# Causal mask of the even layer's prompt attention moved to bf16 operands, and the activation-table preloads around the first norm's roots merged

A Trainium2 kernel in raw Bass, reviewed for correctness before it was run.

## The reference

~~~python
import functools
import jax, jax.numpy as jnp
from jax import lax
import numpy as np
D_MODEL = 1024
BATCH = 1
SEQ = 1024
DEPTH = 2
DEC_BATCH = 8
DEC_SEQ = 8
PAST_LEN = 1024
PAGE_SIZE = 128
N_EVEN = (DEPTH + 1) // 2
N_ODD = DEPTH // 2
H_A = 8
HD_A = 64
W_A = H_A * HD_A
H_B = 8
BW_B = 64
W_B = H_B * BW_B
CONV_B = 4
C_LRU = 8.0
H_C = 8
CW_C = 128
W_C = H_C * CW_C
CHUNK = 128
D_FF = 3 * D_MODEL
CONV_F = 3
Q_BLOCK = 128
EPS = 1e-6
D_IN_EVEN = 3 * W_A + 2 * W_B
kernel_name = "stickbreak_rglru_chunkmlp_convffn_step"
def rmsnorm(x, g):
    xf = x.astype(jnp.float32)
    y = xf * lax.rsqrt(jnp.mean(xf * xf, axis=-1, keepdims=True) + EPS)
    return (y * g.astype(jnp.float32)).astype(x.dtype)
def causal_dwconv(x, buf, w, b):
    width = w.shape[0]
    t = x.shape[1]
    xp = jnp.concatenate([buf.astype(x.dtype), x], axis=1)
    y = b
    for j in range(width):
        y = y + w[j] * xp[:, j:j + t]
    return y, xp[:, xp.shape[1] - (width - 1):]
def sb_attend(q, k, v, bias, q_pos, k_pos):
    z = (jnp.einsum('bqhd,bkhd->bhqk', q, k).astype(jnp.float32) * (HD_A ** -0.5)
         + bias.astype(jnp.float32)[None, :, None, None])
    causal = k_pos[None, :] < q_pos[:, None]
    log_keep = jnp.where(causal, jax.nn.log_sigmoid(-z), 0.0)
    log_after = lax.cumsum(log_keep, axis=3, reverse=True) - log_keep
    w = jnp.where(causal, jnp.exp(jax.nn.log_sigmoid(z) + log_after), 0.0)
    return jnp.einsum('bhqk,bkhd->bqhd', w.astype(v.dtype), v)
def sb_prompt(q, k, v, bias):
    b, t, h, d = q.shape
    nb = t // Q_BLOCK
    qb = jnp.moveaxis(q.reshape(b, nb, Q_BLOCK, h, d), 1, 0)
    qpos = jnp.arange(t, dtype=jnp.int32).reshape(nb, Q_BLOCK)
    kpos = jnp.arange(t, dtype=jnp.int32)
    ob = lax.map(lambda a: sb_attend(a[0], k, v, bias, a[1], kpos), (qb, qpos))
    return jnp.moveaxis(ob, 0, 1).reshape(b, t, h, d)
def sb_cached(q, k, v, bias, k_past, v_past):
    past = k_past.shape[1]
    t = q.shape[1]
    k_all = jnp.concatenate([k_past.astype(k.dtype), k], axis=1)
    v_all = jnp.concatenate([v_past.astype(v.dtype), v], axis=1)
    q_pos = past + jnp.arange(t, dtype=jnp.int32)
    k_pos = jnp.arange(past + t, dtype=jnp.int32)
    return sb_attend(q, k_all, v_all, bias, q_pos, k_pos)
def _lin_combine(prev, nxt):
    a1, b1 = prev
    a2, b2 = nxt
    return a1 * a2, a2 * b1 + b2
def rglru(xc, h0, w_r, b_r, w_i, b_i, lam):
    b, t, _ = xc.shape
    xf = xc.astype(jnp.float32).reshape(b, t, H_B, BW_B)
    r = jax.nn.sigmoid(jnp.einsum('bthc,hcd->bthd', xf, w_r.astype(jnp.float32)) + b_r)
    i = jax.nn.sigmoid(jnp.einsum('bthc,hcd->bthd', xf, w_i.astype(jnp.float32)) + b_i)
    log_a = -C_LRU * r * jax.nn.softplus(-lam.astype(jnp.float32))
    a = jnp.exp(log_a).reshape(b, t, W_B)
    u = (jnp.sqrt(-jnp.expm1(2.0 * log_a)) * (i * xf)).reshape(b, t, W_B)
    u = u.at[:, 0].add(a[:, 0] * h0.astype(jnp.float32))
    _, h = lax.associative_scan(_lin_combine, (a, u), axis=1)
    return h.astype(xc.dtype), h[:, -1].astype(xc.dtype)
def even_mixer(xn, h0, conv_buf, attend, w_in, gq, gk, sb_bias, w_conv, b_conv, w_r, b_r, w_i, b_i, lam, w_out):
    b, t, _ = xn.shape
    proj = xn @ w_in
    q, k, v, xb, gb = jnp.split(proj, [W_A, 2 * W_A, 3 * W_A, 3 * W_A + W_B], axis=-1)
    q = rmsnorm(q.reshape(b, t, H_A, HD_A), gq)
    k = rmsnorm(k.reshape(b, t, H_A, HD_A), gk)
    v = v.reshape(b, t, H_A, HD_A)
    o_a = attend(q, k, v, sb_bias).reshape(b, t, W_A)
    xc, new_buf = causal_dwconv(xb, conv_buf, w_conv, b_conv)
    h, h_last = rglru(xc, h0, w_r, b_r, w_i, b_i, lam)
    o_b = h * jax.nn.gelu(gb)
    out = jnp.concatenate([o_a, o_b], axis=-1) @ w_out
    return out, k, v, h_last, new_buf
def chunk_mix(v, w_s, b_s):
    b, t, h, c = v.shape
    nc = -(-t // CHUNK)
    vp = jnp.pad(v, ((0, 0), (0, nc * CHUNK - t), (0, 0), (0, 0))).reshape(b, nc, CHUNK, h, c)
    w = w_s * jnp.tril(jnp.ones((CHUNK, CHUNK), w_s.dtype))
    o = jnp.einsum('hts,bnshc->bnthc', w, vp) + jnp.swapaxes(b_s, 0, 1)[:, :, None]
    return o.reshape(b, nc * CHUNK, h, c)[:, :t]
def odd_mixer(xn, w_in, gv, w_s, b_s, w_out):
    b, t, _ = xn.shape
    z = jax.nn.gelu(xn @ w_in)
    u, v = jnp.split(z, 2, axis=-1)
    v = rmsnorm(v.reshape(b, t, H_C, CW_C), gv.reshape(H_C, CW_C))
    vm = chunk_mix(v, w_s, b_s).reshape(b, t, W_C)
    return (u * vm) @ w_out, v.reshape(b, t, W_C)
def conv_ffn(xn, buf, w_g, w_u, w_c, b_c, w_d):
    g = xn @ w_g
    gc, new_buf = causal_dwconv(g, buf, w_c, b_c)
    return (jax.nn.gelu(gc) * (xn @ w_u)) @ w_d, new_buf
def setup_inputs(seed: int = 0) -> dict:
    key = jax.random.key(seed)
    ks = iter(jax.random.split(key, 48))
    f32 = jnp.float32
    def nrm(shape, scale):
        return jax.random.normal(next(ks), shape, f32) * scale
    n_pages = PAST_LEN // PAGE_SIZE
    n_used = DEC_BATCH * n_pages
    n_pool = (n_used * 5) // 4
    perm = jax.random.permutation(next(ks), n_pool)
    page_table = perm[:n_used].reshape(DEC_BATCH, n_pages).astype(jnp.int32)
    u = jax.random.uniform(next(ks), (N_EVEN, H_B, BW_B), f32, minval=0.9, maxval=0.999)
    sig = u ** (1.0 / C_LRU)
    lru_lambda = jnp.log(sig) - jnp.log1p(-sig)
    sb_bias = jax.random.uniform(next(ks), (N_EVEN, H_A), f32, minval=-8.0, maxval=-6.0)
    return {
        "x_prompt": nrm((BATCH, SEQ, D_MODEL), 1.0),
        "x_sample": nrm((DEC_BATCH, DEC_SEQ, D_MODEL), 1.0),
        "cache_k": nrm((N_EVEN, n_pool, PAGE_SIZE, H_A, HD_A), 1.0),
        "cache_v": nrm((N_EVEN, n_pool, PAGE_SIZE, H_A, HD_A), 1.0),
        "state_lru_h": nrm((N_EVEN, DEC_BATCH, W_B), 0.5),
        "state_lru_conv": nrm((N_EVEN, DEC_BATCH, CONV_B - 1, W_B), 1.0),
        "state_ffn_conv": nrm((DEPTH, DEC_BATCH, CONV_F - 1, D_FF), 1.0),
        "page_table": page_table,
        "g_mix": 1.0 + nrm((DEPTH, D_MODEL), 0.02),
        "g_ffn": 1.0 + nrm((DEPTH, D_MODEL), 0.02),
        "w_in_even": nrm((N_EVEN, D_MODEL, D_IN_EVEN), D_MODEL ** -0.5),
        "g_q": 1.0 + nrm((N_EVEN, HD_A), 0.02),
        "g_k": 1.0 + nrm((N_EVEN, HD_A), 0.02),
        "sb_bias": sb_bias,
        "w_conv_lru": nrm((N_EVEN, CONV_B, W_B), CONV_B ** -0.5),
        "b_conv_lru": nrm((N_EVEN, W_B), 0.02),
        "w_rgate": nrm((N_EVEN, H_B, BW_B, BW_B), BW_B ** -0.5),
        "b_rgate": nrm((N_EVEN, H_B, BW_B), 0.02),
        "w_igate": nrm((N_EVEN, H_B, BW_B, BW_B), BW_B ** -0.5),
        "b_igate": nrm((N_EVEN, H_B, BW_B), 0.02),
        "lru_lambda": lru_lambda,
        "w_out_even": nrm((N_EVEN, W_A + W_B, D_MODEL), (W_A + W_B) ** -0.5),
        "w_in_odd": nrm((N_ODD, D_MODEL, 2 * W_C), D_MODEL ** -0.5),
        "g_v": 1.0 + nrm((N_ODD, W_C), 0.02),
        "w_spatial": nrm((N_ODD, H_C, CHUNK, CHUNK), CHUNK ** -0.5),
        "b_spatial": 1.0 + nrm((N_ODD, H_C, CHUNK), 0.1),
        "w_out_odd": nrm((N_ODD, W_C, D_MODEL), W_C ** -0.5),
        "w_gate": nrm((DEPTH, D_MODEL, D_FF), D_MODEL ** -0.5),
        "w_up": nrm((DEPTH, D_MODEL, D_FF), D_MODEL ** -0.5),
        "w_ffn_conv": nrm((DEPTH, CONV_F, D_FF), CONV_F ** -0.5),
        "b_ffn_conv": nrm((DEPTH, D_FF), 0.02),
        "w_down": nrm((DEPTH, D_FF, D_MODEL), D_FF ** -0.5),
    }
def reference(x_prompt, x_sample, cache_k, cache_v, state_lru_h, state_lru_conv, state_ffn_conv, page_table,
              g_mix, g_ffn, w_in_even, g_q, g_k, sb_bias, w_conv_lru, b_conv_lru, w_rgate, b_rgate, w_igate, b_igate,
              lru_lambda, w_out_even, w_in_odd, g_v, w_spatial, b_spatial, w_out_odd,
              w_gate, w_up, w_ffn_conv, b_ffn_conv, w_down):
    bp, tp = x_prompt.shape[0], x_prompt.shape[1]
    bs = x_sample.shape[0]
    n_pages = page_table.shape[1]
    past = n_pages * PAGE_SIZE
    yp, ys = x_prompt, x_sample
    h0_p = jnp.zeros((bp, W_B), x_prompt.dtype)
    cbuf_p = jnp.zeros((bp, CONV_B - 1, W_B), x_prompt.dtype)
    fbuf_p = jnp.zeros((bp, CONV_F - 1, D_FF), x_prompt.dtype)
    last_chunk_start = ((tp - 1) // CHUNK) * CHUNK
    kp_l, vp_l, ks_l, vs_l, hp_l, hs_l, cp_l, cs_l = [], [], [], [], [], [], [], []
    chp_l, chs_l, fp_l, fs_l = [], [], [], []
    for l in range(DEPTH):
        if l % 2 == 0:
            e = l // 2
            ev = (w_in_even[e], g_q[e], g_k[e], sb_bias[e], w_conv_lru[e], b_conv_lru[e], w_rgate[e], b_rgate[e],
                  w_igate[e], b_igate[e], lru_lambda[e], w_out_even[e])
            k_past = cache_k[e][page_table].reshape(bs, past, H_A, HD_A)
            v_past = cache_v[e][page_table].reshape(bs, past, H_A, HD_A)
            attend_s = functools.partial(sb_cached, k_past=k_past, v_past=v_past)
            m_p, k_p, v_p, h_p, c_p = even_mixer(rmsnorm(yp, g_mix[l]), h0_p, cbuf_p, sb_prompt, *ev)
            m_s, k_s, v_s, h_s, c_s = even_mixer(rmsnorm(ys, g_mix[l]), state_lru_h[e], state_lru_conv[e],
                                                 attend_s, *ev)
            kp_l.append(k_p); vp_l.append(v_p); ks_l.append(k_s); vs_l.append(v_s)
            hp_l.append(h_p); hs_l.append(h_s); cp_l.append(c_p); cs_l.append(c_s)
        else:
            o = l // 2
            od = (w_in_odd[o], g_v[o], w_spatial[o], b_spatial[o], w_out_odd[o])
            m_p, vr_p = odd_mixer(rmsnorm(yp, g_mix[l]), *od)
            m_s, vr_s = odd_mixer(rmsnorm(ys, g_mix[l]), *od)
            chp_l.append(vr_p[:, last_chunk_start:]); chs_l.append(vr_s)
        yp = yp + m_p
        ys = ys + m_s
        fw = (w_gate[l], w_up[l], w_ffn_conv[l], b_ffn_conv[l], w_down[l])
        f_p, fb_p = conv_ffn(rmsnorm(yp, g_ffn[l]), fbuf_p, *fw)
        f_s, fb_s = conv_ffn(rmsnorm(ys, g_ffn[l]), state_ffn_conv[l], *fw)
        yp = yp + f_p
        ys = ys + f_s
        fp_l.append(fb_p); fs_l.append(fb_s)
    return (yp, ys,
            jnp.stack(kp_l), jnp.stack(vp_l), jnp.stack(ks_l), jnp.stack(vs_l),
            jnp.stack(hp_l), jnp.stack(hs_l), jnp.stack(cp_l), jnp.stack(cs_l),
            jnp.stack(chp_l), jnp.stack(chs_l), jnp.stack(fp_l), jnp.stack(fs_l))
_drawn_inputs = setup_inputs
def setup_inputs(seed=0):
    import zlib
    import numpy as np
    out = dict(_drawn_inputs(seed))
    spreads = {}
    factors = {'g_q': 8.0,
     'g_k': 2.924,
     'sb_bias': 3.824,
     'b_rgate': 8.0,
     'b_igate': 7.991,
     'g_v': 2.86,
     'b_ffn_conv': 3.828}
    for name, (base, spread) in spreads.items():
        noise = np.random.default_rng([zlib.crc32(name.encode()), seed]).standard_normal(out[name].shape)
        drawn = base * np.exp(spread * noise) if base else spread * noise
        out[name] = __import__('jax').numpy.asarray(drawn.astype(out[name].dtype))
    for name, factor in factors.items():
        out[name] = (out[name] * factor).astype(out[name].dtype)
    return out
~~~

## The kernel before

This version passed the check below.

Parts that the change does not touch are left out, as marked.

~~~python
from contextlib import ExitStack
import concourse.bass as bass
from concourse import mybir
F32 = mybir.dt.float32
F32R = mybir.dt.float32r
ACT = mybir.ActivationFunctionType
ALU = mybir.AluOpType
P = 128
D = 1024
KT = D // P
SEQ = 1024
NSEQ, SLEN = 8, 8
NS = NSEQ * SLEN
CH = 364
T = 3 * CH
USED = SEQ + NS
PAGE, PAGES = 128, 8
HD = 64
FF = 3 * D
FT = FF // P
EPS = 1e-6
MASKED = -1.0e30
class Order:
    def __init__(self, eng, sem):
        self.eng, self.sem, self.base, self.k = eng, sem, 0, 0
        self.last = None
    def did(self, inst):
        inst.then_inc(self.sem, 1)
        self.k += 1
        self.last = (self.sem, self.base + self.k)
    def raises(self, inst, sem, value):
        inst.then_inc(sem, 1)
        self.last = (sem, value)
    def after(self):
        self.eng.wait_ge(*self.last)
    def enter(self, i, per):
        self.start, self.per = self.base + self.k, per
        self.base, self.k = self.start + i * per, 0
    def leave(self, trips):
        assert self.k == self.per, (self.k, self.per)
        self.base, self.k = self.start + trips * self.per, 0
class Weights:
    def __init__(self, nc, ctx):
        self.raw = ctx.enter_context(nc.sbuf_tensor("w_raw", [P, 2, D], F32))
        self.hi = ctx.enter_context(nc.sbuf_tensor("w_hi_part", [P, 2, D], F32R))
        self.lo = ctx.enter_context(nc.sbuf_tensor("w_lo_part", [P, 2, D], F32R))
        self.in0 = ctx.enter_context(nc.semaphore("slab_in_even"))
        self.in1 = ctx.enter_context(nc.semaphore("slab_in_odd"))
        self.skew = 0
        self.s_hi = ctx.enter_context(nc.semaphore("slab_hi_ready"))
        self.s_lo = ctx.enter_context(nc.semaphore("slab_lo_ready"))
        self.used = ctx.enter_context(nc.semaphore("slab_used"))
    def load(self, sp, n, par, src):
        sp.wait_ge(self.s_lo, n + 1)
        dst = self.raw[:, par, :]
        if len(src.shape) == 3:
            dst = dst.rearrange("p (k m) -> p k m", k=src.shape[1])
        sp.dma_start(dst, src).then_inc(self.in1 if par else self.in0, 16)
    def split_hi(self, act, n, half, par, free=None, dst=None):
# ... lines 60 to 79 left out
def chunks(buf):
    return buf.rearrange("p (c n) -> p c n", c=3)
def chunk(c):
    return slice(c * CH, min((c + 1) * CH, USED))
def width(c):
    return chunk(c).stop - chunk(c).start
def dense(pe, bank, pairs, x_ready=None):
    last = len(pairs) - 1
    mm = None
    for k, (w_hi, w_lo, x_hi, x_lo) in enumerate(pairs):
        if x_ready:
            x_ready(k)
        for step, (w, x) in enumerate(((w_hi, x_hi), (w_lo, x_hi), (w_hi, x_lo))):
            for c in range(3):
                mm = pe.matmul(bank[:, c, 0:width(c)], w, x[:, chunk(c)],
                               start=(k == 0 and step == 0), stop=(k == last and step == 2))
    return mm
class Core:
    def __init__(self, nc, ctx, dram):
        self.nc, self.dram = nc, dram
        def sb(name, shape, dt=F32):
            return ctx.enter_context(nc.sbuf_tensor(name, shape, dt))
        self.x = sb("x_residual", [P, KT, T])
        self.rb = sb("rms_scale", [P, T])
        self.ident = sb("identity", [P, P])
        self.ones = sb("all_ones", [P, P])
        self.par = sb("params", [P, 76])
        self.w = Weights(nc, ctx)
        self.ps = ctx.enter_context(nc.psum_tensor("psum_all", [P, 8, 512], F32))
        self.bank_a, self.bank_b = self.ps[:, 0:3, :], self.ps[:, 3:6, :]
        self.phase, self.phase_sems = "", []
        self.slabs = 0
    def even_constants(self, ctx):
        def sb(name, shape):
            return ctx.enter_context(self.nc.sbuf_tensor(name, shape, F32))
        self.blk = sb("ones_by_head", [P, P])
        self.unseen = sb("minus_where_key_not_before_query", [P, P])
        self.gate_par = sb("lru_gate_params", [P, 4, 4])
        self.lru_conv0 = sb("lru_conv_state", [P, 4, 24])
        self.lru_h0 = sb("lru_h_state", [P, 4, 8])
        self.bias = sb("stick_bias", [P, 8])
    def sem(self, name):
        self.phase_sems.append(self.nc.alloc_semaphore(name + self.phase))
        return self.phase_sems[-1]
    def free_sems(self):
        self.nc.clear_and_free_semaphores(self.phase_sems)
        self.phase_sems = []
        self.nc.all_engine_barrier()
    def g_mix(self, layer, k):
        return self.par[:, layer * KT + k:layer * KT + k + 1]
    def g_ffn(self, layer, k):
        return self.par[:, 16 + layer * KT + k:16 + layer * KT + k + 1]
def square_slab(weight, col):
    return weight.rearrange("(k p) n -> p k n", p=P)[:, :, bass.ds(col, P)]
class Load:
    def __init__(self, core, xs, prow, crow, hrow, sm):
        self.core, self.xs, self.prow, self.crow, self.hrow, self.sm = core, xs, prow, crow, hrow, sm
        def sem(name):
            return core.sem(name + "_load")
        self.x_in = [sem(f"x_rows_in{t}") for t in range(9)]
        (self.small_in, self.const_ready, self.tr_done, self.masks_ready, self.act_copied, self.dve_copied,
         self.small_tr, self.small_copied, self.dve_step, self.exp_ready, self.pad_ready) = (sem(n) for n in (
             "params_in", "const_ready", "transposed", "masks_ready", "act_copied", "dve_copied", "small_transposed",
             "small_copied", "dve_step", "exp_ready", "pad_ready"))
        self.groups = [(t, g) for t in range(9) for g in range(2)]
    def x_rows(self, eng, t):
        dr, xs = self.core.dram, self.xs
        if t < 8:
            eng.dma_start(xs[:, t, :], dr["x_prompt"][0].rearrange("(t p) n -> t p n", p=P)[t]
                          ).then_inc(self.x_in[t], 16)
# ... lines 150 to 158 left out
    def small_rows(self, pool):
        dr, prow, small_in = self.core.dram, self.prow, self.small_in
        rows = [(0, "g_mix"), (16, "g_ffn"), (32, "b_conv_lru"), (36, "w_conv_lru"), (64, "g_v"), (60, "lru_lambda")]
        for at, name in rows:
            a = dr[name].rearrange("a b -> (a b)") if name != "w_conv_lru" and name != "lru_lambda" else \
                (dr[name].rearrange("a b c -> (a b c)"))
            n = a.shape[0] // P
            pool.dma_start(prow[at:at + n, :], a.rearrange("(r c) -> r c", c=P)).then_inc(small_in, 16)
        for at, name in ((52, "b_rgate"), (56, "b_igate")):
# ... lines 168 to 175 left out
    def gpsimd(self, pool):
        core, w, const_ready, masks_ready = self.core, self.core.w, self.const_ready, self.masks_ready
        pool.sem_inc(w.s_lo, 2)
        pool.memset(core.ident[:, :], 0.0).then_inc(const_ready, 1)
        pool.memset(core.ones[:, :], 1.0).then_inc(const_ready, 1)
        pool.memset(core.blk[:, :], 0.0).then_inc(const_ready, 1)
        pool.wait_ge(const_ready, 3)
        pool.affine_select(out=core.ident[:, :], in_=core.ident[:, :], compare_op=ALU.not_equal, fill=1.0,
                           base=0, pattern=[[-1, P]], channel_multiplier=1).then_inc(const_ready, 1)
        self.small_rows(pool)
        pool.memset(core.unseen[:, :], 0.0).then_inc(masks_ready, 1)
        pool.wait_ge(masks_ready, 1)
        pool.affine_select(out=core.unseen[:, :], in_=core.unseen[:, :], compare_op=ALU.is_gt, fill=MASKED,
                           base=0, pattern=[[-1, P]], channel_multiplier=1).then_inc(masks_ready, 1)
        pool.wait_ge(masks_ready, 2)
# ... lines 191 to 197 left out
    def tensor(self, pe):
# ... lines 199 to 201 left out
        for n, (t, g) in enumerate(self.groups):
# ... lines 203 to 207 left out
            for q in range(4):
                k = 4 * g + q
                mm = pe.transpose(core.ps[:, n % 6, q * P:q * P + rows], xs[0:rows, t, k * P:(k + 1) * P],
                                  core.ident[0:rows, 0:rows])
            mm.then_inc(self.tr_done, 1)
            if n == 15:
                self.small(pe)
    def small(self, pe):
        core = self.core
        pe.wait_ge(self.small_in, 16 * 15)
        pe.transpose(core.ps[:, 6, 0:74], self.prow[:, :], core.ident[0:74, 0:74])
        for q in range(4):
            pe.transpose(core.ps[:, 6, 80 + 24 * q:104 + 24 * q], self.crow[:, q * P:(q + 1) * P],
                         core.ident[0:24, 0:24])
            mm = pe.transpose(core.ps[:, 6, 176 + 8 * q:184 + 8 * q], self.hrow[:, q * P:(q + 1) * P],
                              core.ident[0:8, 0:8])
        mm.then_inc(self.small_tr, 1)
    def copy_group(self, eng, copy, n, done):
# ... lines 226 to 242 left out
    def columns_ready(self, act, k):
        if k == 4:
            act.wait_ge(self.dve_copied, 9)
    def exp_act(self, act):
        act.wait_ge(self.dve_step, 2)
        act.activation(self.sm[:, 2, :], self.sm[:, 1, :], ACT.Exp, scale=-1.0).then_inc(self.exp_ready, 1)
# ... lines 249 to 296 left out
class Norm:
    def __init__(self, core, ctx, tag, act_hi, act_lo, sums, squares, gain):
        self.core, self.hi, self.lo, self.sums, self.sq, self.gain = core, act_hi, act_lo, sums, squares, gain
        def sem(name):
            return core.sem(name + tag)
        self.s_hi, self.s_lo, self.s_sq = sem("xn_hi"), sem("xn_lo"), sem("squares")
        self.s_sum, self.s_mm, self.s_root, self.s_rb = sem("sq_sums"), sem("sum_mm"), sem("roots"), sem("rb_ready")
    def split_act(self, act, before):
        for k in range(KT):
            before(k)
            act.activation(self.hi[:, k, :], self.core.x[:, k, :], ACT.Copy,
                           scale=self.gain(k)).then_inc(self.s_hi, 1)
    def squares_act(self, act):
        for k in range(KT):
            if k >= 3:
                act.wait_ge(self.s_sum, k - 2)
            dst = self.sums[:, :] if k == 0 else self.sq[k % 2]
            act.activation(dst, self.core.x[:, k, :], ACT.Square).then_inc(self.s_sq, 1)
    def split_dve(self, dve):
        for k in range(KT):
            dve.wait_ge(self.s_hi, k + 1)
            dve.scalar_tensor_tensor(self.lo[:, k, :], self.core.x[:, k, :], self.gain(k),
                                     self.hi[:, k, :].bitcast(F32), ALU.mult, ALU.subtract).then_inc(self.s_lo, 1)
    def sums_dve(self, dve):
        for k in range(1, KT):
            dve.wait_ge(self.s_sq, k + 1)
            if k > 1:
                dve.wait_ge(self.s_sum, k - 1)
            dve.tensor_tensor(self.sums[:, :], self.sums[:, :], self.sq[k % 2], ALU.add).then_inc(self.s_sum, 1)
    def sums_pe(self, pe):
        pe.wait_ge(self.s_sum, KT - 1)
        for c in range(3):
            if c == 2:
                pe.wait_ge(self.s_root, 1)
            pe.matmul(self.core.ps[:, 6 + c % 2, 0:CH], self.core.ones[:, :], self.sums[:, c * CH:(c + 1) * CH],
                      start=True, stop=True).then_inc(self.s_mm, 1)
    def roots_act(self, act):
        act.preload_act_table_set("natural_log_exp_and_others")
        for c in range(3):
            act.wait_ge(self.s_mm, c + 1)
            act.activation(self.core.rb[:, c * CH:(c + 1) * CH], self.core.ps[:, 6 + c % 2, 0:CH], ACT.Ln,
                           scale=1.0 / D, bias=EPS).then_inc(self.s_root, 1)
        act.wait_ge(self.s_root, 3)
        act.activation(self.core.rb[:, :], self.core.rb[:, :], ACT.Exp, scale=-0.5).then_inc(self.s_rb, 1)
    def scale_dve(self, dve):
        dve.wait_ge(self.s_rb, 1)
CUT = ((0, 384), (384, 768), (768, T))
CUT_USED = CUT[0:2] + ((768, USED),)
SLABS = "xqkvg"
GROUP = len(SLABS)
SIDE = (
    (("x", 0), ("split", "q"), ("root", -1), ("gelu", -1)),
    (("x", 1), ("scan", -1)),
    (("x", 2), ("q", 0), ("out", -1)),
    (("q", 1), ("split", "k"), ("conv", 0)),
    (("q", 2), ("conv", 1), ("square", "q")),
    (("k", 0), ("split", "v"), ("qs", 0), ("qs", 1), ("qs", 2), ("k", 1), ("scale", "q")),
    (("k", 2), ("norm", "q"), ("r", 0), ("i", 0), ("square", "k")),
    (("v", 0), ("split", "g"), ("r", 1), ("i", 1), ("r", 2), ("i", 2)),
    (("v", 1), ("vt", 0), ("ks", 0), ("ks", 1), ("ks", 2), ("scale", "k"), ("decay", 0)),
    (("g", 0), ("vt", 1), ("norm", "k"), ("gain", 0)),
    (("v", 2), ("g", 1), ("kt", 0), ("kt", 1)),
    (("g", 2), ("split", "x"), ("vt", 2), ("kt", 2)),
)
LANES = 3
def side_items(step):
    for slot, items in enumerate(SIDE):
        for kind, which in items:
            group = step + 1
            if kind in ("root", "gelu", "scan", "out"):
                group = step
            if kind == "split":
# ... lines 369 to 377 left out
def attention_units():
    units = []
    for pair in range(4):
        for qb in range(8):
# ... lines 382 to 384 left out
            else:
                units.append((pair, qb, 512, n - 512, True, True, False))
                units.append((pair, qb, 0, 512, False, False, True))
    return units
def cached_items(slot):
# ... lines 390 to 401 left out
def slot_order(step, slot, units):
    per = len(units) // 4
    u = per * step + slot
    first = [("L", u, 0), ("L", u, 1)] if 0 <= u < len(units) else []
    turned = [("T", u - 1, 0), ("T", u - 1, 1)] if u > 0 else []
    opened = [("O", u - 1, 0)] if u > 0 and units[u - 1][5] else []
    items = [(kind, which, group) for s, kind, which, group in side_items(step) if s == slot]
    if step < 3 or slot == 0:
        return first + turned + items + opened
    items = cached_items(slot)
    return first + items[0:4] + turned + items[4:] + opened
class BankTable:
    def __init__(self, units):
# ... lines 415 to 467 left out
def phase_even(core, mix, k_sample, spill):
# ... lines 469 to 472 left out
    NU, PER = len(units), len(SIDE)
    KEYS, NEW = PAGES * PAGE, PAGES * PAGE + SLEN
    with ExitStack() as ctx:
        def sb(name, shape, dt=F32):
            return ctx.enter_context(nc.sbuf_tensor(name, shape, dt))
# ... lines 478 to 503 left out
        qd = nb[:, 0:4 * NSEQ * 32].rearrange("p (c s r) -> p c s r", c=4, s=NSEQ)
        table = sb("page_table", [1, NSEQ * PAGES], mybir.dt.int64)
        cst = sb("block_constants", [P, 16])
        row_bias = sb("row_bias", [P, 2])
# ... lines 508 to 512 left out
        with ExitStack() as proj:
            act_hi = proj.enter_context(nc.sbuf_tensor("in_hi_even", [P, KT, T], F32R))
            act_lo = proj.enter_context(nc.sbuf_tensor("in_lo_even", [P, KT, T], F32R))
        with ExitStack() as rows:
            def row_buffer(name, shape):
                return rows.enter_context(nc.sbuf_tensor(name, shape, F32))
            x_rows = row_buffer("x_rows", [P, 9, D])
            row_buffer("behind_x_rows", [P, 7072])
            intake = Load(core, x_rows, row_buffer("param_rows", [74, P]), row_buffer("conv_state_rows", [24, 512]),
                        row_buffer("h_state_rows", [8, 512]), softplus_steps)
        kp = sb("k_pages", [P, 4, 4, 512])
# ... lines 524 to 526 left out
        vn = [sb("v_new_even", [SLEN, 512])[:, :], vn_odd[:, :]]
        norm = Norm(core, ctx, "_even", act_hi, act_lo, nb, [take_all[:, 0:3, :].rearrange("p a b -> p (a b)")[:, 0:T],
                                                           xb[:, 4:4 + T]], lambda k: core.g_mix(0, k))
        filled, read_dve, read_act = sem("filled"), sem("read_by_dve"), sem("read_by_act")
# ... lines 531 to 549 left out
        emptied_by = dict(dve=read_dve, act=read_act, kept=kept, taken=taken, o_out=o_out, st_ready=st_ready,
                          kept_s=kept_s, taken_s=taken_s)
        block = ctx.enter_context(nc.Block())
        w_in, w_out = dr["w_in_even"][0], dr["w_out_even"][0]
        column = dict(x=1536, q=0, k=512, v=1024, g=2048)
# ... lines 555 to 566 left out
        def page_loader(eng, cache):
            pages = cache.rearrange("n t h d -> n t (h d)")
            def load(s, pg, dst, arrived):
                number = eng.value_load(table[:, bass.ds(s * PAGES + pg, 1)].bitcast(mybir.dt.int32)[0:1, 0:1],
                                        min_val=0, max_val=pages.shape[0] - 1)
                eng.dma_start(dst, pages[bass.ds(number, 1)].rearrange("o t c -> (o t) c")).then_inc(arrived, 16)
            return load
        @block.sync
        def _(sp):
            intake.sync(sp)
            sp.wait_ge(intake.act_copied, 9)
            sp.wait_ge(intake.dve_copied, 9)
            sp.wait_ge(intake.pad_ready, 1)
            for k in range(KT):
                sp.dma_start(spill[:, k, :], core.x[:, k, :]).then_inc(spilled, 16)
# ... lines 582 to 659 left out
        def _(pe):
# ... lines 661 to 679 left out
            def first_slab():
                w.wait_ready(pe, 0)
                for k in range(KT):
                    pe.wait_ge(norm.s_lo, k + 1)
                    col = slice(k * P, (k + 1) * P)
                    for s, (wt, xt) in enumerate(((w.hi, act_hi), (w.lo, act_hi), (w.hi, act_lo))):
# ... lines 686 to 697 left out
                          ).then_inc(filled, 1)
            def square_sums(key):
                kind, c, group = key
                a, b = CUT[c]
                free(key)
                pe.wait_ge(squared, 2 * group + "qk".index(kind[0]) + 1)
                pe.matmul(lane(key), core.blk[:, :], nb[:, a:b], start=True, stop=True).then_inc(filled, 1)
            def rows(key):
                kind, c, group = key
                free(key)
                if kind == "vt":
                    wait_emptied(pe, ("v", c, group))
                else:
                    pe.wait_ge(normed, 2 * group + 2)
                for q, (t, m) in enumerate(tiles_of(c)):
                    src = vt[:, q * P:q * P + m] if kind == "vt" else kt[group % 2][:, t * P:t * P + m]
                    mm = pe.transpose(bank(key, q * P, (q + 1) * P, m), src, core.ident[:, :])
                mm.then_inc(filled, 1)
            def logits(u):
                pair, qb, lo, n, diagonal, _, _ = units[u]
                if u % PER == 0:
                    pe.wait_ge(normed, 2 * pair + 2)
                for h in range(2):
                    b = h * HD
                    key = ("L", u, h)
                    free(key)
                    mm = pe.matmul(bank(key, 0, n), mix[b:b + HD, pair, qb * P:(qb + 1) * P],
                                   kt[pair % 2][b:b + HD, lo:lo + n], start=True, stop=not diagonal,
                                   skip_group_check=True)
                    if not diagonal:
                        mm.then_inc(filled, 1)
                if diagonal:
                    for h in range(2):
                        pe.matmul(bank(("L", u, h), n - P, n), core.ident[:, :], core.unseen[:, :], start=False,
                                  stop=True, skip_group_check=True).then_inc(filled, 1)
            def weights(u):
                n = units[u][3]
                for h in range(2):
                    key = ("T", u, h)
                    free(key)
                    pe.wait_ge(weighted, 2 * u + h + 1)
                    if not units[u][4]:
                        pe.wait_ge(edged, banks.edges[u] - 1 + h)
                    for q in range(n // P):
                        mm = pe.transpose(bank(key, q * P, (q + 1) * P), take[u % 2][h][:, q * P:(q + 1) * P],
                                          core.ident[:, :])
                    mm.then_inc(filled, 1)
            opened = {}
            def values(u):
                pair, qb, lo, n, _, opens, closes = units[u]
                if u % PER == 0:
                    wait_emptied(pe, ("vt", 2, pair))
                if opens:
                    opened[pair, qb] = ("O", u, 0)
                    free(("O", u, 0))
                o = banks.bank[opened[pair, qb]]
                wait_emptied(pe, ("T", u, 0))
                wait_emptied(pe, ("T", u, 1))
                for q in range(n // P):
                    for h in range(2):
                        b = h * HD
                        mm = pe.matmul(core.ps[b:b + HD, o, 0:P], vtok[pair % 2][:, lo // P + q, b:b + HD],
                                       wtr[:, h, q * P:(q + 1) * P], start=opens and q == 0,
                                       stop=closes and q == n // P - 1, skip_group_check=True)
                mm.then_inc(pv_done, 1)
            def states():
                free(("P", 0, 0))
                pe.wait_ge(h_ready, 4)
                for j in range(4):
                    mm = pe.transpose(bank(("P", 0, 0), j * P, (j + 1) * P, 36), pk[:, j, :], core.ident[:, :])
                mm.then_inc(pk_tr, 1)
            def cached_keys(s, part):
# ... lines 770 to 775 left out
                for g in range(4):
                    mm = pe.transpose(bank(key, g * P, (g + 1) * P), kp[:, q, g, c * P:(c + 1) * P], core.ident[:, :])
                mm.then_inc(filled, 1)
            def cached_logits(s):
# ... lines 780 to 791 left out
            def new_logits():
# ... lines 793 to 795 left out
                new = core.ps[:, 7, 0:32].rearrange("p (u t) -> p u t", u=4)
                pe.matmul(new, core.ident[:, :], cst[:, 0:8].unsqueeze(1).to_broadcast((P, 4, 8)),
                          start=True, stop=False, skip_group_check=True)
                for s in range(NSEQ):
                    for c in range(4):
                        mm = pe.matmul(core.ps[32 * c:32 * c + 32, 7, (s // 2) * 8:(s // 2) * 8 + 8], qd[:, c, s, :],
                                       k_sample[:, c, SLEN * s:SLEN * (s + 1)], start=False, stop=s == NSEQ - 1,
                                       skip_group_check=True)
                mm.then_inc(new_done, 1)
            def cached_weights(u, part):
# ... lines 806 to 808 left out
                if part == 2:
                    mm = pe.transpose(bank(key, 0, P, SLEN), take_s[:, KEYS:NEW], core.ident[:, :])
                else:
                    for g in range(4):
                        pg = 4 * part + g
                        mm = pe.transpose(bank(key, g * P, (g + 1) * P), take_s[:, pg * P:(pg + 1) * P],
                                          core.ident[:, :])
                mm.then_inc(filled, 1)
            def cached_values(u):
# ... lines 818 to 822 left out
                for a in range(2):
                    pe.wait_ge(v_in[a], 128 * (u + 1))
                    pe.wait_ge(vn_in[a], 16 * (u + 1))
                    for pg in range(PAGES):
                        for c in range(4):
                            pe.matmul(core.ps[32 * c:32 * c + 32, 7, a * P:(a + 1) * P],
                                      wtr_s[:, pg, 32 * c:32 * c + 32], vp[:, a, pg, c * P:(c + 1) * P],
                                      start=pg == 0, stop=False, skip_group_check=True)
                    for c in range(4):
                        mm = pe.matmul(core.ps[32 * c:32 * c + 32, 7, a * P:(a + 1) * P], wtn[:, 32 * c:32 * c + 32],
                                       vn[a][:, c * P:(c + 1) * P], start=False, stop=True, skip_group_check=True)
                    mm.then_inc(pv_s, 1)
            def cached_finish(u):
# ... lines 836 to 840 left out
                mm.then_inc(fin_done, 1)
            intake.tensor(pe)
            first_slab()
            for step in range(-1, 4):
                for slot in slots_of(step):
                    u = PER * step + slot
                    pending = u > 0 and step < 3
                    for key in in_order(step, slot):
# ... lines 849 to 853 left out
                        elif kind in SLABS:
                            if (kind, part) == ("x", 0):
                                continue
                            project(key, (lambda: weights(u - 1)) if pending else None)
                            pending = False
                            if key == ("q", 1, 0):
                                norm.sums_pe(pe)
                        elif kind in ("r", "i"):
                            gate(key)
                        elif kind in ("qs", "ks"):
                            square_sums(key)
                        elif kind in ("vt", "kt"):
                            rows(key)
                        elif kind == "P":
                            states()
                        elif kind == "N":
                            new_logits()
                        elif kind == "K":
                            cached_keys(which, part)
                        elif kind == "Z":
                            cached_logits(which)
                        elif kind == "W":
                            cached_weights(which, part)
                        elif kind == "V":
                            cached_values(which)
                        elif kind == "F":
                            cached_finish(which)
                    if u > 0:
                        values(u - 1)
            for part in range(3):
                cached_weights(3, part)
            cached_values(3)
            cached_finish(3)
        @block.scalar
        def _(act):
            intake.scalar(act)
            norm.split_act(act, lambda k: intake.columns_ready(act, k))
            w.split_hi(act, 1, 0, 1)
            norm.squares_act(act)
            act.preload_act_table_set("natural_log_exp_and_others")
            intake.exp_act(act)
            norm.roots_act(act)
            def sigmoids(u):
                pair, _, _, n, _, _, _ = units[u]
                if u == 0:
                    act.wait_ge(bias_ready, 1)
                if u >= 2:
                    wait_filled(act, ("T", u - 2, 1))
                    act.wait_ge(scanned, 2 * u)
                    if not units[u - 1][4]:
                        act.wait_ge(edged, banks.edges[u - 1])
                for dst, sign, done, bias in ((keep, -0.125, kept, nbias), (take, 0.125, taken, core.bias)):
                    for h in range(2):
                        key = ("L", u, h)
                        if dst is keep:
                            wait_filled(act, key)
                        act.activation(dst[u % 2][h][:, 0:n], bank(key, 0, n), ACT.Sigmoid,
                                       scale=sign, bias=bias[:, 2 * pair + h:2 * pair + h + 1]).then_inc(done, 1)
            def transposed(u):
                n = units[u][3]
                wait_filled(act, ("T", u, 0))
                if u:
                    act.wait_ge(pv_done, u)
                act.copy(wtr[:, 0, 0:n], bank(("T", u, 0), 0, n)).then_inc(read_act, 1)
            def split(which, group):
                n = slab_number(which, group)
                before = n - 2
                w.split_hi(act, n, n // 2, n % 2, (filled, banks.at[SLABS[before % GROUP], 2, before // GROUP]))
            def rows(key):
                kind, c, group = key
                wait_filled(act, key)
                src = bank(key, 0, 3 * P).rearrange("p (t c) -> p t c", c=P)
                if kind == "vt":
                    dst = vtok[group % 2][:, 3 * c:3 * c + 3, :]
                    if group >= 2 and c == 0:
# ... lines 929 to 1043 left out
        def _(pool):
            intake.gpsimd(pool)
            pool.memset(bd[:, :, :], 0.0).then_inc(bd_zero, 1)
            pool.memset(cst[0:8, :], 0.0).then_inc(made, 1)
# ... lines 1048 to 1099 left out
        def _(dve):
            o = Order(dve, dve_step)
            intake.vector(dve)
            norm.split_dve(dve)
            norm.sums_dve(dve)
            intake.softplus(dve)
            o.did(dve.memset(xb[:, 0:3], 0.0))
            dve.tensor_scalar(nbias[:, :], core.bias[:, :], -1.0, None, ALU.mult).then_inc(bias_ready, 1)
            norm.scale_dve(dve)
            dve.wait_ge(spilled, 128)
            def scan(u):
# ... lines 1111 to 1253 left out
            def side(key):
# ... lines 1255 to 1257 left out
                elif kind == "conv":
                    conv(which, group)
                elif kind == "norm":
                    r = "qk".index(which)
                    buf = kt[group % 2] if r else mix[:, group, :]
# ... lines 1263 to 1308 left out
class Lead:
# ... lines 1310 to 1335 left out
    def sums_pe(self, pe):
        pe.wait_ge(self.s_sum, KT - 1)
        for c in range(3):
            if c == 2:
                pe.wait_ge(self.s_root, 1)
            pe.matmul(self.core.ps[:, 6 + c % 2, 0:CH], self.core.ones[:, :], self.core.rb[:, c * CH:(c + 1) * CH],
                      start=True, stop=True).then_inc(self.s_mm, 1)
    def roots_act(self, act):
        act.preload_act_table_set("natural_log_exp_and_others")
        for c in range(3):
            act.wait_ge(self.s_mm, c + 1)
# ... lines 1347 to 1352 left out
class FfnParams:
# ... lines 1354 to 1369 left out
    def turn(self, pe):
        ps, ident = self.core.ps, self.core.ident
        pe.wait_ge(self.small_in, 16 * 8)
        for q in range(4):
            pe.transpose(ps[:, 6, 96 * q:96 * q + 96], self.rows[:, q * P:(q + 1) * P], ident[0:96, 0:96])
        pe.transpose(ps[:, 7, 0:96], self.prow, ident[0:96, 0:96]).then_inc(self.small_tr, 1)
    def copy(self, act):
        ps = self.core.ps
# ... lines 1378 to 1440 left out
class Ffn:
    TURNS = FT // 2
# ... lines 1443 to 1461 left out
    def turns(self, eng, body, order=None, per=0):
        with eng.Fori(0, self.TURNS - 1) as i:
            if order:
                order.enter(i, per)
            body(i, False)
            if order:
                order.leave(self.TURNS - 1)
# ... lines 1469 to 1523 left out
    def tensor(self, pe, behind_down=None):
# ... lines 1525 to 1543 left out
        def state_rows():
            pe.wait_ge(self.gc_ready, FT)
            for g in range(6):
                mm = pe.transpose(core.ps[0:72, 6 + g // 4, (g % 4) * P:(g % 4 + 1) * P],
                                  b.pk[:, 4 * g:4 * g + 4, :].rearrange("p q c -> p (q c)"), core.ident[:, :])
            mm.then_inc(self.rows_tr, 1)
        pe.wait_ge(self.before.evac, KT - 1)
# ... lines 1551 to 1555 left out
        def body(i, last):
# ... lines 1557 to 1561 left out
            if not last:
                pe.wait_ge(self.hl_ready, 2 * i + 2)
                for m in range(KT):
                    pe.wait_ge(self.evac, q + 6 + m)
                    dense(pe, self.down_bank(m, False), [operands(m, k) for k in range(2)]
                          ).then_inc(self.down_done, 1)
                return
# ... lines 1569 to 1583 left out
    def scalar(self, act):
        w, n0, b = self.core.w, self.n0, self.buf
        j0 = n0 - self.skew
        self.before.lead.roots_act(act)
        def split(n, half, slot, raw, j):
            w.split_hi_at(act, n, half, raw, w.hi[:, slot, :], (w.used, j + 1))
# ... lines 1590 to 1695 left out
class Rows:
# ... lines 1697 to 1701 left out
    def tensor(self, pe, m):
# ... lines 1703 to 1708 left out
        for t in range(8):
            mm = pe.transpose(self.core.ps[:, 6 + t // 4, (t % 4) * P:(t % 4 + 1) * P],
                              self.core.x[:, m, t * P:(t + 1) * P], self.core.ident[:, :])
            if t % 4 == 3:
                mm.then_inc(self.turned, 1)
    def sample(self, pe, half):
        for q in range(4):
            mm = pe.transpose(self.core.ps[0:NS, half, q * P:(q + 1) * P], self.core.x[:, 4 * half + q, SEQ:SEQ + NS],
                              self.core.ident[:, :])
        mm.then_inc(self.s_turned, 1)
    def scalar(self, act):
# ... lines 1720 to 1752 left out
class Odd:
# ... lines 1754 to 1812 left out
    def project(self, pe, h, is_u):
        w, n0 = self.core.w, self.n0
        w.wait_ready(pe, n0 + 2 * h + is_u)
        for c in range(3):
# ... lines 1817 to 1827 left out
            mm.then_inc(self.lane_filled, 1)
    def first(self, pe):
        w = self.core.w
        w.wait_ready(pe, self.n0)
# ... lines 1832 to 1949 left out
    def vector(self, dve, out):
# ... lines 1951 to 1961 left out
        def sums(h):
            dve.wait_ge(self.squared, 3 * h + 3)
            if h == 0:
                dve.wait_ge(self.padded, 2)
            dve.tensor_reduce(b.ss[:, :], b.vtok[:, :, :], mybir.AxisListType.X, ALU.add).then_inc(self.summed, 1)
        def tokens(h):
            dve.wait_ge(self.scaled, h + 1)
# ... lines 1969 to 2022 left out
def phase_rest(core, mix, spill):
# ... lines 2024 to 2026 left out
    def tensors(stack, names, shape, dt=F32):
        return [stack.enter_context(nc.sbuf_tensor(n, shape, dt)) for n in names]
# ... lines 2029 to 2162 left out
def build(nc, dram):
    with ExitStack() as ctx:
        core = Core(nc, ctx, dram)
        spill = nc.dram_tensor("x_spill", (P, KT, T), F32, kind="Internal").ap()
        with ExitStack() as even:
            mix = even.enter_context(nc.sbuf_tensor("mixed_even", [P, KT, T], F32))
            core.even_constants(even)
            k_sample = even.enter_context(nc.sbuf_tensor("k_sample_columns", [P, 4, NS], F32))
# ... lines 2171 to 2173 left out
OUTS = [("y_prompt", (1, SEQ, D)), ("y_sample", (NSEQ, SLEN, D)),
# ... lines 2175 to 2180 left out
_INS = ["x_prompt", "x_sample", "cache_k", "cache_v", "state_lru_h", "state_lru_conv", "state_ffn_conv", "page_table",
# ... lines 2182 to 2184 left out
def kernel(**inputs):
# ... lines 2186 to 2191 left out
    for name in _INS:
# ... lines 2193 to 2196 left out
        dram[name] = nc.dram_tensor(f"in_{name}_dram", a.shape, _mybir.dt.from_np(a.dtype), kind="ExternalInput").ap()
    for i, (name, shape) in enumerate(OUTS):
        dram[name] = nc.dram_tensor(f"out_{i}_dram", shape, _mybir.dt.float32, kind="ExternalOutput").ap()
# ... lines 2200 to 2203 left out
~~~

## The change

The causal mask is added to each diagonal logits block by an identity matmul that accumulates onto the query-key product. The mask needs only zeros and a very large negative number, so its matmul can take bf16 operands instead of fp32 and cost TensorE less. The SBUF footprint stays the same, because the halved mask pays for a short identity. On ScalarE, the softplus exponential moves inside the norm's root routine, so the shared Ln/Exp table set is preloaded once instead of twice.

~~~diff
--- before.py
+++ after.py
@@ -2,8 +2,9 @@
 import concourse.bass as bass
 from concourse import mybir
 F32 = mybir.dt.float32
 F32R = mybir.dt.float32r
+BF16 = mybir.dt.bfloat16
 ACT = mybir.ActivationFunctionType
 ALU = mybir.AluOpType
 P = 128
 D = 1024
@@ -109,12 +110,13 @@
         self.bank_a, self.bank_b = self.ps[:, 0:3, :], self.ps[:, 3:6, :]
         self.phase, self.phase_sems = "", []
         self.slabs = 0
     def even_constants(self, ctx):
-        def sb(name, shape):
-            return ctx.enter_context(self.nc.sbuf_tensor(name, shape, F32))
+        def sb(name, shape, dt=F32):
+            return ctx.enter_context(self.nc.sbuf_tensor(name, shape, dt))
         self.blk = sb("ones_by_head", [P, P])
-        self.unseen = sb("minus_where_key_not_before_query", [P, P])
+        self.unseen = sb("minus_where_key_not_before_query", [P, P], BF16)
+        self.ident16 = sb("identity_short", [P, P], BF16)
         self.gate_par = sb("lru_gate_params", [P, 4, 4])
         self.lru_conv0 = sb("lru_conv_state", [P, 4, 24])
         self.lru_h0 = sb("lru_h_state", [P, 4, 8])
         self.bias = sb("stick_bias", [P, 8])
@@ -329,10 +331,11 @@
             if c == 2:
                 pe.wait_ge(self.s_root, 1)
             pe.matmul(self.core.ps[:, 6 + c % 2, 0:CH], self.core.ones[:, :], self.sums[:, c * CH:(c + 1) * CH],
                       start=True, stop=True).then_inc(self.s_mm, 1)
-    def roots_act(self, act):
+    def roots_act(self, act, first):
         act.preload_act_table_set("natural_log_exp_and_others")
+        first(act)
         for c in range(3):
             act.wait_ge(self.s_mm, c + 1)
             act.activation(self.core.rb[:, c * CH:(c + 1) * CH], self.core.ps[:, 6 + c % 2, 0:CH], ACT.Ln,
                            scale=1.0 / D, bias=EPS).then_inc(self.s_root, 1)
@@ -727,9 +730,9 @@
                     if not diagonal:
                         mm.then_inc(filled, 1)
                 if diagonal:
                     for h in range(2):
-                        pe.matmul(bank(("L", u, h), n - P, n), core.ident[:, :], core.unseen[:, :], start=False,
+                        pe.matmul(bank(("L", u, h), n - P, n), core.ident16[:, :], core.unseen[:, :], start=False,
                                   stop=True, skip_group_check=True).then_inc(filled, 1)
             def weights(u):
                 n = units[u][3]
                 for h in range(2):
@@ -889,11 +892,9 @@
             intake.scalar(act)
             norm.split_act(act, lambda k: intake.columns_ready(act, k))
             w.split_hi(act, 1, 0, 1)
             norm.squares_act(act)
-            act.preload_act_table_set("natural_log_exp_and_others")
-            intake.exp_act(act)
-            norm.roots_act(act)
+            norm.roots_act(act, intake.exp_act)
             def sigmoids(u):
                 pair, _, _, n, _, _, _ = units[u]
                 if u == 0:
                     act.wait_ge(bias_ready, 1)
~~~

## The check

The check is the build for the chip, then a run in the instruction-level simulator with its race detector on. The run must end, and the outputs must be finite and agree with the reference within bounds. The ways it can end:

A. it passes
B. a data race: two accesses to the same memory (SBUF, PSUM or DRAM) that nothing orders, a PSUM bank conflict among them
C. a semaphore race: a wait that different increments can meet, or an increment or clear that is not ordered with a wait and can change what the wait sees
D. deadlock or hang: instructions wait on each other for ever, whether the build finds the cycle, the simulator stops, or the run times out
E. NaN or inf turns up in an output or on the way
F. wrong values: finite, but they differ from the reference by more than the check allows
G. a read of memory that was never written or still holds another tile's data, or an access out of bounds
H. the build refuses the kernel: no space, an operand or instruction that the hardware rules do not allow, or a check of the builder such as low-precision accumulation
I. the chip stops the program with an error

## The review, before the run

**1. `core.ident16`: who writes it.** This is the place that deserves the least trust.

The change allocates `self.ident16 = sb("identity_short", [P, P], BF16)`. It reads it in `pe.matmul(bank(("L", u, h), n - P, n), core.ident16[:, :], core.unseen[:, :], start=False, ...)`. A producer should be a memset plus `affine_select`, or a cast copy from `core.ident`.

- `Load.gpsimd` builds `core.ident`, `core.ones`, `core.blk` and `core.unseen`. No hunk touches it.
- The hunk offsets agree. The second hunk leaves the file two lines longer, and the next starts at `-329` / `+331`. No net line was added between them, and no hunk shows a replaced line there.
- Later hunks cover only `roots_act`, this matmul and the ScalarE prologue.
- The omitted regions are unchanged, and the earlier kernel had no tensor of this name, so they cannot write it.

Nothing writes `ident16`, and no semaphore announces it. It is allocated in `even_constants`, right after `Core` and `mixed_even`, before any phase has released SBUF. Its bytes therefore do not hold an older identity by luck. They are never-written memory, which the simulator fills with NaN.

**2. When it is read.** `logits(u)` takes this branch for every unit with `diagonal` true. Query block 0 has only its diagonal 128 keys, so the read comes at the first attention unit, for both heads. All 128 x 128 stationary values are unwritten.

If the read itself is not refused, each PSUM element of the block becomes a sum of NaN products. The `Sigmoid` activations, the scan, `take`, the transposes and `values` then carry NaN into `mix` and `y_prompt`. The masked half does not hide it, because the whole block is poisoned.

**3. The bf16 mask.** `unseen` is still written by `pool.memset` and `affine_select` with `fill=MASKED`. bf16 has fp32's exponent range, so -1e30 stays finite and its rounding is irrelevant after the sigmoid's ±0.125 scale. A true bf16 identity would be exact. Both operands of the changed matmul are bf16, so they agree. The order from the mask writes to PE is not changed.

**4. PSUM.** The fp32 product runs with `start=True, stop=not diagonal`. The mask matmul accumulates with `start=False` on columns `n-P:n`, at the same 128 partitions. The Trainium skill's PSUM page says that accumulation follows written bits set by TensorE. The first matmul has set them, and bf16 operands still accumulate in fp32. Each diagonal head still raises `filled` once; the non-diagonal path is untouched. Counts match the passing version.

**5. SBUF space.** `unseen` falls from 512 to 256 bytes per partition and `ident16` adds 256. The total is unchanged.

**6. ScalarE prologue.** The old order was preload, `intake.exp_act`, preload, three `Ln`, `Exp`. The new order is preload, `first(act)` (which is `intake.exp_act`), three `Ln`, `Exp`. The set `natural_log_exp_and_others` holds both functions, as the skill's ScalarE page states, so one load suffices.

`exp_act` still waits `dve_step >= 2` at the same point, before `s_mm`. The `s_root` increments are still three, and PE still waits for one before its third matmul reuses bank 6. No new cycle of waits appears.

**7. Signature.** `Norm.roots_act` gains `first`, and the visible call passes it. `self.before.lead.roots_act(act)` goes to `Lead`, which defines its own one-argument method, so no call breaks.

**8. Build rules.** Operands start at partition 0 with full 128-row shapes. A bf16 memset and an in-place `affine_select` raise no visible objection. A hidden fp32 use of `unseen` is the only residual build risk.

The doubt left is how the fault is reported: as a read of unwritten memory, or as the NaN it yields. The first wrong event is the read at the mask matmul.

Chances: A 3%, B 1%, C 1%, D 1%, E 31%, F 2%, G 56%, H 4%, I 1%.

Forecast: G

## The result

The version read memory that it had not written, or went out of bounds.

~~~text
RuntimeError: Attempt to read data for sbuf tensor identity_short (id: 17) accessed memory that's uninitialized
~~~

## The repair

A later version passed the same check. Against the failing version:

~~~diff
--- before.py
+++ after.py
@@ -183,19 +183,23 @@
         pool.memset(core.blk[:, :], 0.0).then_inc(const_ready, 1)
         pool.wait_ge(const_ready, 3)
         pool.affine_select(out=core.ident[:, :], in_=core.ident[:, :], compare_op=ALU.not_equal, fill=1.0,
                            base=0, pattern=[[-1, P]], channel_multiplier=1).then_inc(const_ready, 1)
         self.small_rows(pool)
         pool.memset(core.unseen[:, :], 0.0).then_inc(masks_ready, 1)
         pool.wait_ge(masks_ready, 1)
         pool.affine_select(out=core.unseen[:, :], in_=core.unseen[:, :], compare_op=ALU.is_gt, fill=MASKED,
                            base=0, pattern=[[-1, P]], channel_multiplier=1).then_inc(masks_ready, 1)
-        pool.wait_ge(masks_ready, 2)
+        pool.memset(core.ident16[:, :], 0.0).then_inc(masks_ready, 1)
+        pool.wait_ge(masks_ready, 3)
+        pool.affine_select(out=core.ident16[:, :], in_=core.ident16[:, :], compare_op=ALU.not_equal, fill=1.0,
+                           base=0, pattern=[[-1, P]], channel_multiplier=1).then_inc(masks_ready, 1)
+        pool.wait_ge(masks_ready, 4)
         pool.wait_ge(const_ready, 4)
         pool.memset(core.blk[0:HD, 0:HD], 1.0).then_inc(const_ready, 1)
         pool.wait_ge(const_ready, 5)
         pool.memset(core.blk[HD:P, HD:P], 1.0).then_inc(const_ready, 1)
         pool.wait_ge(const_ready, 6)
         w.split_lo(pool, 0, 0)
         w.split_lo(pool, 1, 1)
     def tensor(self, pe):
         core, xs = self.core, self.xs
~~~

## Why

**The fault.** The change allocates a new tensor, `self.ident16 = sb("identity_short", [P, P], BF16)`, and makes it an operand of the causal-mask matmul: `pe.matmul(bank(("L", u, h), n - P, n), core.ident16[:, :], core.unseen[:, :], start=False, ...)`. It adds no instruction that writes `ident16`.

The omitted lines cannot write it either. The change does not touch them, and the earlier kernel had no tensor of that name. Allocating an SBUF tensor reserves bytes and puts no identity in them. The old operand, `core.ident`, was filled by a `memset` and an `affine_select` in `Load.gpsimd`. The switch to the short copy kept the reader and had no such producer.

**The order of events.** `Load.gpsimd` builds `core.ident`, `core.ones`, `core.blk` and `core.unseen`. TensorE later reaches a unit whose `diagonal` flag is true. It issues the query-key products of both heads with `stop=not diagonal`, then for each head the mask matmul on columns `n - P` to `n`. That matmul reads all 128 x 128 values of `ident16`, none of which was ever written.

The simulator refuses the read: "Attempt to read data for sbuf tensor identity_short (id: 17) accessed memory that's uninitialized". The message names the tensor and not the instruction. The mask matmul is the only reader of `ident16` in the program, so it must be the instruction. The check stops at the read, before any NaN could travel to an output.

**What the repair does.** Two instructions remove the fault. `pool.memset(core.ident16[:, :], 0.0)` writes every byte. `pool.affine_select(out=core.ident16[:, :], ..., compare_op=ALU.not_equal, fill=1.0, ...)` then puts ones on the diagonal, with the same arguments that build `core.ident`. Together they make a true identity, whose zeros and ones bf16 holds exactly, so this is a cure. The memset alone would probably have silenced the message, but it would have left a zero matrix and so a mask of zeros (not run).

**The waits.** `masks_ready` now counts four increments: the memset and select of `unseen`, then the memset and select of `ident16`. The wait at 3 replaces the wait at 2. Only three increments have been issued when it stands, so it needs all of them, and it orders the `ident16` memset before its select. It still covers the select of `unseen`. `pool.wait_ge(masks_ready, 4)` then holds Pool until the identity is finished, before the later `blk` writes and the `split_lo` calls.

**What has nothing to do with it.** The ScalarE part of the change, `norm.roots_act(act, intake.exp_act)` with one preload removed, stays unchanged in the later version that passed. So do the bf16 dtype of `unseen` and the bf16 accumulation onto an fp32 product. The pass clears all of these under this check.

**What is not settled.** The unit at which the read was refused is not printed. The path by which TensorE learns that Pool has finished the masks lies in omitted lines. The `split_lo` calls that follow the last wait are the likely carrier, but the printed text does not show their increments.

## On a chip

It would do harm on a chip: the mask matmul would multiply `unseen` by whatever bytes SBUF held at that address, so the diagonal logits would be wrong, and even all-zero bytes would leave keys at or after the query unmasked. This rests on the code, which never writes the operand; what SBUF holds at kernel start is not shown, and the fault was not run on a chip.

## The review in hindsight

The review named the cause and the letter. The deciding step was to take the new name and look for its writer: "No hunk touches it" for `Load.gpsimd`, backed by the line offsets of the hunks, and "the earlier kernel had no tensor of this name, so they cannot write it" for the omitted regions. That closed the question without seeing the hidden lines.

It put 31% on NaN in an output or on the way because it left open whether the simulator would refuse the read or deliver NaN. The run shows a refusal.

One claim went further than the printed text. "Query block 0 has only its diagonal 128 keys, so the read comes at the first attention unit" depends on lines of `attention_units` that are left out, and the tool message does not confirm the unit. The forecast did not need it, since any diagonal unit reads the tensor.

The remarks that the SBUF total is unchanged, that the bf16 mask stays finite and that the merged preload is harmless agree with the repaired version, which kept all three and passed.

## What to carry to other kernels

When a change swaps an operand for a newly allocated tensor, find the instruction that writes the new tensor before looking at anything else; the producer of the old operand does not carry over. Omitted but unchanged code does not mention a name that the change introduces, so unless a changed line hands the tensor to such code, the diff can usually settle the question. A constant that needs two steps, such as a memset and then a select, also needs a wait or an explicit drain between them, and its readers must be ordered after the last step. A fill that only makes the bytes defined is not a repair if the values are still wrong.
